# A change to a kernel

A Trainium2 kernel in raw Bass. Each change is traced through the code before it is run; then its result is given, and at the end why.

## The inputs

From the reference program:

~~~python
D_MODEL = 1024
BATCH = 1
SEQ = 256
DEPTH = 1
PLE_DIM = 256
HEAD_DIM = 64
NSA_HEADS = 8
NSA_KV_GROUPS = 2
NSA_GROUP_SIZE = NSA_HEADS // NSA_KV_GROUPS
NSA_CMP_LEN = 32
NSA_CMP_STRIDE = 16
NSA_SLC_BLOCK = 64
NSA_SLC_TOPK = 16
NSA_LOCAL_BLOCKS = 2
NSA_WINDOW = 512
DSA_HEADS = 8
IDX_HEADS = 8
IDX_DIM = 32
DSA_TOPK_MAX = 256
Q_BLOCK = 128
REL_BUCKETS = 32
REL_MAX_EXACT = 16
REL_MAX_DIST = 128
N_EXPERTS = 32
TOP_K = 4
D_FF = 1024
SWIGLU_LIMIT = 7.0
SWIGLU_ALPHA = 1.702
MOE_ROWS = 256
EPS = 1e-6
NEG_INF = -1e30
NSA_W = NSA_HEADS * HEAD_DIM
DSA_W = DSA_HEADS * HEAD_DIM
IN_SPLITS = (NSA_W, 6 * NSA_KV_GROUPS * HEAD_DIM, 3 * NSA_HEADS, DSA_W, DSA_W, DSA_W,
             IDX_HEADS * IDX_DIM, IDX_DIM, IDX_HEADS, D_MODEL, D_MODEL)
D_IN = sum(IN_SPLITS)
kernel_name = "hybrid_nsa_dsa_moe_block"
_drawn_inputs = setup_inputs
def setup_inputs(seed: int = 0) -> dict:
    key = jax.random.key(seed)
    ks = jax.random.split(key, 32)
    f32 = jnp.float32
    def nrm(k, shape, fan_in):
        return jax.random.normal(k, shape, f32) * (fan_in ** -0.5)
    def gain(k, shape):
        return 1.0 + 0.1 * jax.random.normal(k, shape, f32)
    L, dh = DEPTH, HEAD_DIM
    return {
        "x": jax.random.normal(ks[0], (BATCH, SEQ, D_MODEL), f32),
        "p": jax.random.normal(ks[1], (DEPTH, BATCH, SEQ, PLE_DIM), f32),
        "w_in": nrm(ks[2], (L, D_MODEL, D_IN), D_MODEL),
        "g_mix": gain(ks[3], (L, D_MODEL)),
        "g_q_nsa": gain(ks[4], (L, dh)),
        "g_k_nsa": gain(ks[5], (L, dh)),
        "g_q_dsa": gain(ks[6], (L, dh)),
        "g_k_dsa": gain(ks[7], (L, dh)),
        "pe_ck": 0.5 * jax.random.normal(ks[8], (L, NSA_CMP_LEN, dh), f32),
        "w_ck1": nrm(ks[9], (L, NSA_CMP_LEN, dh, dh), NSA_CMP_LEN * dh),
        "w_ck2": nrm(ks[10], (L, dh, dh), dh),
        "pe_cv": 0.5 * jax.random.normal(ks[11], (L, NSA_CMP_LEN, dh), f32),
        "w_cv1": nrm(ks[12], (L, NSA_CMP_LEN, dh, dh), NSA_CMP_LEN * dh),
        "w_cv2": nrm(ks[13], (L, dh, dh), dh),
        "w_branch_a": nrm(ks[14], (L, NSA_W, D_MODEL), NSA_W),
        "w_branch_b": nrm(ks[15], (L, DSA_W, D_MODEL), DSA_W),
        "w_out": nrm(ks[16], (L, D_MODEL, D_MODEL), D_MODEL),
        "rel_bias": 0.5 * jax.random.normal(ks[17], (REL_BUCKETS, NSA_HEADS + DSA_HEADS), f32),
        "g_ffn": gain(ks[18], (L, D_MODEL)),
        "w_router": nrm(ks[19], (L, D_MODEL, N_EXPERTS), D_MODEL),
        "b_router": 0.01 * jax.random.normal(ks[20], (L, N_EXPERTS), f32),
        "w_e1": nrm(ks[21], (L, N_EXPERTS, D_MODEL, 2 * D_FF), D_MODEL),
        "b_e1": 0.01 * jax.random.normal(ks[22], (L, N_EXPERTS, 2 * D_FF), f32),
        "w_e2": nrm(ks[23], (L, N_EXPERTS, D_FF, D_MODEL), D_FF),
        "b_e2": 0.01 * jax.random.normal(ks[24], (L, N_EXPERTS, D_MODEL), f32),
        "g_ple": gain(ks[25], (L, D_MODEL)),
        "w_ple": nrm(ks[26], (L, PLE_DIM, D_MODEL), PLE_DIM),
        "w_ple_gate": nrm(ks[27], (L, D_MODEL, D_MODEL), D_MODEL),
    }
def setup_inputs(seed=0):
    import zlib
    import numpy as np
    out = dict(_drawn_inputs(seed))
    spreads = {}
    factors = {'b_router': 2.967, 'b_e1': 8.0, 'b_e2': 8.0, 'g_ple': 3.34}
    for name, (base, spread) in spreads.items():
        noise = np.random.default_rng([zlib.crc32(name.encode()), seed]).standard_normal(out[name].shape)
        drawn = base * np.exp(spread * noise) if base else spread * noise
        out[name] = __import__('jax').numpy.asarray(drawn.astype(out[name].dtype))
    for name, factor in factors.items():
        out[name] = (out[name] * factor).astype(out[name].dtype)
    return out
~~~

## The kernel

This version passes the check below. Parts that the changes do not touch are left out, as marked.

~~~python
import math
from contextlib import ExitStack
import numpy as np
import concourse.bass as bass
from concourse import mybir
F32 = mybir.dt.float32
BF16 = mybir.dt.bfloat16
I32 = mybir.dt.int32
ALU = mybir.AluOpType
ACT = mybir.ActivationFunctionType
AX = mybir.AxisListType
P = 128
SEQ, DM = 256, 1024
TT = SEQ // P
KT = DM // P
DH, HEADS, GROUPS, HPG = 64, 8, 2, 4
CMP_LEN, CMP_STRIDE = 32, 16
NCMP = (SEQ - CMP_LEN) // CMP_STRIDE + 1
# ... lines 19 to 22 left out
NE, TOPK, DFF = 32, 4, 1024
LIMIT, ALPHA = 7.0, 1.702
EPS = 1e-6
NEG = -1e30
BLOCKED, TAKEN = -3e38, -3.4e38
PLE = 256
# ... lines 29 to 38 stand in the diff
O_NQ, O_KV, O_NG, O_DQ, O_DK, O_DV, O_IQ, O_IK, O_IW, O_GA = 0, 512, 1280, 1304, 1816, 2328, 2840, 3096, 3128, 3136
ZW = O_GA
CHUNKS = [(O_IQ, O_GA - O_IQ), (O_DQ, 512), (O_DK, 512), (O_NQ, 512), (O_KV, 512), (O_KV + 512, O_DQ - O_KV - 512),
          (O_DV, 512), (O_GA, 512), (O_GA + 512, 512), (O_GA + 1024, 512), (O_GA + 1536, 512)]
# ... lines 43 to 77 left out
def block_kernel(nc, io, out):
    ctx = ExitStack()
    with ctx:
        def sb(name, words):
            return ctx.enter_context(nc.sbuf_tensor(name, [P, words], F32))
        def sem(name):
            return ctx.enter_context(nc.semaphore(name))
        ring = sb("ring", PIECES * 4096)
        wbuf = sb("wbuf", 4 * 4096)
        xres = sb("xres", TT * DM)
        hT = sb("hT", KT * SEQ)
        gat = sb("gat", TT * 2 * DM)
        oT = sb("oT", 2 * 4 * SEQ)
        misc = sb("misc", 2000)
        ps = [ctx.enter_context(nc.psum_tensor(f"ps{b}", [P, 512], F32)) for b in range(8)]
        class Take:
            def __init__(self, t, at=0):
                self.t, self.at = t, at
            def __call__(self, *shape, parts=P, dt=F32):
                n = int(np.prod(shape))
                words = n if dt != BF16 else (n + 1) // 2
                ap = self.t[0:parts, self.at:self.at + words]
                self.at += words
                if dt != F32:
                    ap = ap.bitcast(dt)
                if len(shape) == 2:
                    ap = ap.rearrange("p (a b) -> p a b", a=shape[0])
                if len(shape) == 3:
                    ap = ap.rearrange("p (a b c) -> p a b c", a=shape[0], b=shape[1])
                assert self.at <= self.t.shape[1], (self.at, self.t.shape)
                return ap
# ... lines 109 to 115 left out
        ident, tri, ones, iota1 = m(128), m(128), m(128), m(2, 64)
# ... lines 117 to 119 left out
        wr, br = m(KT, NE), m(NE)
        rs, ssx = m(2), m(2)
        half = m(64)
        lgx, ex = m(TT, NE), m(TT, NE)
        Mb = m(TT, NE, dt=BF16)
        tri_ones = m(2, P, dt=BF16)
        top8, lg = m(TT, 8), m(TT, NE)
        sm2, cmax = m(TT, 2), m(1)
        cmaxi = m(1, dt=I32)
# ... lines 129 to 165 left out
        gffn = g0(RUN * P, parts=KT // RUN)
        tab, onehot, erow = g0(16, parts=BUCKETS + 1), g0(384, parts=BUCKETS + 1), g0(384, parts=16)
        ot0 = Take(oT)
# ... lines 169 to 172 left out
        wck1 = wbuf[:, 3 * 4096:3 * 4096 + 2048].rearrange("p (a l e) -> p a l e", a=2, l=16)
        L = ring[:, 22528:24576].rearrange("p (b h s) -> p b h s", b=4, h=2)
        hTv = hT[:, :].rearrange("p (k t) -> p k t", k=KT)
        x = xres[:, :].rearrange("p (t d) -> p t d", t=TT)
        gates = gat[:, :].rearrange("p (t n) -> p t n", t=TT)
        oTv = oT[:, :].rearrange("p (m j t) -> p m j t", m=2, j=4)
        wa = wbuf[:, 0:4096].rearrange("p (j n) -> p j n", j=4)
# ... lines 180 to 204 stand in the diff
        er_rep = nc.dram_tensor("rel_rows_repeated", [16, P, ERW], F32).ap()
        ld_const, ld_consts, ld_x, ld_xb, ld_small, ld_tab, ld_ck = (sem(n) for n in ("ld_const", "ld_consts", "ld_x", "ld_xb", "ld_small", "ld_tab", "ld_ck"))
        ld_w = [sem(f"ld_w{i}") for i in range(4)]
        ld_wab, ld_wo, ld_bias, st_er, st_rep, ld_route, ld_b1, ld_be2, ld_p, ld_ple, ld_ple_gate = (
            sem(n) for n in ("ld_wab", "ld_wo", "ld_bias", "st_er", "st_rep", "ld_route", "ld_b1", "ld_be2", "ld_p", "ld_ple", "ld_ple_gate"))
        piece = [sem(f"piece{i}") for i in range(NS)]
        gates_ready, zeroed, x_sq, x_rs, t_ps, t_ev, z_ps, z_ev = (
            sem(n) for n in ("gates_ready", "zeroed", "x_sq", "x_rs", "t_ps", "t_ev", "z_ps", "z_ev"))
        ikrep_ready, i_ps, i_rl, i_used, score_cut, selm_ready = (
            sem(n) for n in ("ikrep_ready", "i_ps", "i_rl", "i_used", "score_cut", "selm_ready"))
        n_var, n_rs, qn_ready = sem("n_var"), sem("n_rs"), sem("qn_ready")
        er_ps, er_sb = sem("er_ps"), sem("er_sb")
        zb_ready, h_ps, h_exp, hid_ready, kc_ps, kc_copied, v4_ready, kcn_ready = (
            sem(n) for n in ("zb_ready", "h_ps", "h_exp", "hid_ready", "kc_ps", "kc_copied", "v4_ready", "kcn_ready"))
        c_log, c_exp, c_ready = sem("c_log"), sem("c_exp"), sem("c_ready")
        s_ps, s_log, s_exp, s_prob, bd_ready, o_ps, o_ev = (
# ... lines 221 to 229 stand in the diff
                self.eng, self.s, self.n = eng, s, 0
            def __call__(self, ins):
                self.n += 1
                ins.then_inc(self.s, 1)
# ... lines 234 to 237 left out
        def expert_sems(tag):
            names = ("pieces_used", "s_ready", "sel_ready", "xe_ps", "xe_ready", "gc_ready", "lin_ready", "glu_ready", "sig_ready",
                     "act_ready", "at_ps", "at_ready", "wst_ps", "ws_ready", "wst_ready", "out_ready")
            return {n: sem(f"{n}_{tag}") for n in names}
        y_done, pl_ps, pl_ev, pt_ps, pt_ev = (sem(n) for n in ("y_done", "pl_ps", "pl_ev", "pt_ps", "pt_ev"))
        w1 = io["w_e1"][0].rearrange("e (q p r) n -> e q p r n", p=P, r=RUN)
        w2 = io["w_e2"][0].rearrange("e (h p r) n -> e h p r n", p=P, r=RUN2)
        first = dict(s=expert_sems("a"), piece=piece, col=0, visits=NE, pre=1)
        rest = dict(s=expert_sems("b"), piece=[sem(f"piece_b{i}") for i in range(NS)], col=NE, visits=(ROUNDS - 1) * NE, pre=0)
        def position(n):
            return n if n < PLE_AT else n + 1
# ... lines 249 to 255 stand in the diff
            else:
                eng.dma_start(slots[at].rearrange("p (r n) -> p r n", r=RUN2), w2[e, i - UP]).then_inc(signal, 16)
        def load_first(eng, n):
            eng_slot = position(n) % NS
            load(eng, n // PIECES, n % PIECES, eng_slot, piece[eng_slot])
        def rows_of(k):
            at = (k // RUN) * RUN * P + k % RUN
            return slice(at, at + RUN * P - RUN + 1, RUN)
        def expert_pe(te, a):
            s, col = a["s"], a["col"]
            mm, tr = nc.tensor.matmul, nc.tensor.transpose
            G, Lb, O, T = ps[0], ps[1], ps[2], ps[3]
            def gather(start=False):
                for k in range(KT):
                    if start and k % 4 == 0:
                        te.wait_ge(hp_ready, 3 + k // 4)
                    for t in range(TT):
                        for q in range(3):
# ... lines 274 to 284 stand in the diff
            if a is first:
                te.wait_ge(wt_ready, 1)
# ... lines 287 to 293 stand in the diff
                te.wait_ge(s["xe_ready"], it + 1)
                for i in range(UP):
                    at, landed = where(i)
                    te.wait_ge(a["piece"][at], landed)
                    for r in range(RUN):
                        k = RUN * i + r
                        for n in range(4):
                            l = mm((G, Lb)[n // 2][(n % 2) * SLOTS:(n % 2 + 1) * SLOTS, :], xeT[:, k, :],
                                   slots[at][:, r * 2 * DFF + n * 512:r * 2 * DFF + (n + 1) * 512], start=False, stop=k == KT - 1)
# ... lines 303 to 311 stand in the diff
                l.then_inc(s["wst_ps"], 1)
                te.wait_ge(s["s_ready"], it + 2)
                gather()
                te.wait_ge(s["wst_ready"], it + 2)
                te.wait_ge(s["act_ready"], it + 1)
                for j in range(4):
                    l = tr(T[:, j * P:(j + 1) * P], act[:, j:512:RUN2], ident)
                l.then_inc(s["at_ps"], 1)
                te.wait_ge(s["at_ready"], it + 1)
                te.wait_ge(s["xe_ready"], it + 2)
                for i in range(UP, PIECES):
                    at, landed = where(i)
                    te.wait_ge(a["piece"][at], landed)
                    for r in range(RUN2):
                        h = i - UP
                        for n in range(2):
                            l = mm(O[n * SLOTS:(n + 1) * SLOTS, :], actT[:, r, h * SLOTS:(h + 1) * SLOTS],
                                   slots[at][:, r * DM + n * 512:r * DM + (n + 1) * 512], start=h == 0 and r == 0, stop=h == 1 and r == RUN2 - 1)
# ... lines 330 to 346 stand in the diff
            n_max = largest(te) if a is first else None
            te.wait_ge(s["out_ready"], a["visits"] + 1)
            te.wait_ge(s["wst_ready"], a["visits"] + 1)
            scatter().then_inc(y_done, 1)
            return n_max
        def ple_pe(te):
            mm, tr = nc.tensor.matmul, nc.tensor.transpose
            te.wait_ge(ld_p, 16)
            for k in range(2):
                for t in range(TT):
                    l = tr(ps[3][:, k * SEQ + t * P:k * SEQ + (t + 1) * P], pin[:, t, k * P:(k + 1) * P], ident)
# ... lines 358 to 368 left out
        def ple_act(sc):
            sc.wait_ge(pt_ps, 1)
            nc.scalar.copy(pT, ps[3][:, :].rearrange("p (k t) -> p k t", k=2)).then_inc(pt_ev, 1)
            for i in range(4):
                sc.wait_ge(pl_ps, i + 1)
                nc.scalar.copy(pl[:, i // 2, (i % 2) * 512:(i % 2 + 1) * 512], ps[(0, 1, 3, 0)[i]][:, :]).then_inc(pl_ev, 1)
        def expert_act(sc, a):
            s = a["s"]
            if a is first:
                sc.wait_ge(s["wst_ps"], 1)
                nc.scalar.copy(wST, ps[3][:, 0:TT * P]).then_inc(s["wst_ready"], 1)
            def visit(it):
                sc.wait_ge(s["gc_ready"], it + 1)
                nc.scalar.activation(sg, gc, ACT.Sigmoid, scale=ALPHA).then_inc(s["sig_ready"], 1)
                sc.wait_ge(s["wst_ps"], it + (1 + a["pre"]))
                nc.scalar.copy(wST, ps[3][:, 0:TT * P]).then_inc(s["wst_ready"], 1)
                sc.wait_ge(s["at_ps"], it + 1)
                nc.scalar.copy(actT.rearrange("p j t -> p (j t)"), ps[3][:, :]).then_inc(s["at_ready"], 1)
                sc.wait_ge(s["pieces_used"], it * PIECES + PIECES)
                nc.scalar.copy(oe, ps[2][:, :]).then_inc(s["out_ready"], 1)
# ... lines 389 to 397 left out
        def expert_dve(ve, a):
# ... lines 399 to 404 left out
            def pick(e):
                d.tensor_copy(sel, idmod[0:96, e].to_broadcast([96, SLOTS])).then_inc(s["sel_ready"], 1)
            def take_rows():
                d.tensor_tensor(xeT, ps[2][:, :].rearrange("p (k c) -> p k c", k=KT), bc(gT[:, 16:24], SLOTS), ALU.mult).then_inc(s["xe_ready"], 1)
            if a is rest:
                d.memset(oe, 0.0).then_inc(s["out_ready"], 1)
                d.memset(wST, 0.0).then_inc(s["wst_ready"], 1)
                one_hot(slice(col, col + 1))
            if a is rest:
                ve.wait_ge(first["s"]["sel_ready"], NE + 1)
            pick(slice(0, 1))
            if a is first:
                ve.wait_ge(b1_cast, 2)
            ve.wait_ge(s["xe_ps"], 1)
            take_rows()
            with ve.Fori(0, a["visits"]) as it:
                one_hot(bass.ds(it + (col + 1), 1))
                for t in range(TT):
                    l = d.tensor_scalar(wS[:, t, :], iota1.rearrange("p a b -> p (a b)"), rank[:, t, bass.ds(it + col, 1)],
                                        Wt[:, t, bass.ds(it + col, 1)], ALU.is_equal, ALU.mult)
                l.then_inc(s["ws_ready"], 1)
                ve.wait_ge(s["pieces_used"], it * PIECES + UP)
                d.tensor_scalar(gc, ps[0][:, :], LIMIT, None, ALU.min).then_inc(s["gc_ready"], 1)
                d.tensor_scalar(lin, ps[1][:, :], LIMIT, -LIMIT, ALU.min, ALU.max).then_inc(s["lin_ready"], 1)
                ve.wait_ge(s["gc_ready"], it + 1)
                ve.wait_ge(s["lin_ready"], it + 1)
                d.scalar_tensor_tensor(lin, lin, 1.0, gc, ALU.add, ALU.mult).then_inc(s["glu_ready"], 1)
                ve.wait_ge(s["glu_ready"], it + 1)
                ve.wait_ge(s["sig_ready"], it + 1)
                d.tensor_tensor(act, lin, sg, ALU.mult).then_inc(s["act_ready"], 1)
# ... lines 435 to 442 stand in the diff
        with nc.Block() as block:
            @block.sync
            def _(sp):
                x_in = io["x"][0].rearrange("(t p) d -> p t d", p=P)
                sp.dma_start(x[:, :, 0:512], x_in[:, :, 0:512]).then_inc(ld_x, 16)
                sp.dma_start(x[:, :, 512:DM], x_in[:, :, 512:DM]).then_inc(ld_xb, 16)
                w_in = io["w_in"][0].rearrange("(k p) n -> p k n", p=P)
                for c, (o, n) in enumerate(CHUNKS):
# ... lines 451 to 459 left out
                    if c == 1:
# ... lines 461 to 470 left out
                        sp.dma_start(wr.rearrange("p (q r) n -> p q r n", r=RUN), io["w_router"][0].rearrange("(q p r) n -> p q r n", p=P, r=RUN)).then_inc(ld_route, 16)
                        sp.dma_start(br, io["b_router"].to_broadcast([P, NE])).then_inc(ld_route, 16)
# ... lines 473 to 482 left out
                for n in range(5):
                    load_first(sp, n)
                sp.wait_ge(pr_ps, 4)
# ... lines 486 to 497 stand in the diff
                        sp.wait_ge(used, PLE_AT - NS + 1)
                        sp.dma_start(wple, io["w_ple"][0].rearrange("(k p) n -> p k n", p=P)).then_inc(ld_ple, 16)
                        sp.dma_start(pin, io["p"][0, 0].rearrange("(t p) d -> p t d", p=P)).then_inc(ld_p, 16)
                    old = position(n) - NS
# ... lines 502 to 505 left out
                    load_first(sp, n)
                w_gate = io["w_ple_gate"][0].rearrange("(k p) n -> p k n", p=P)
                for i in range(2):
                    sp.wait_ge(used, position(NE * PIECES) + i - NS)
                    sp.dma_start(wple_g[i], w_gate[:, 4 * i:4 * i + 4]).then_inc(ld_ple_gate, 16)
                n_max = largest(sp)
                with sp.If(n_max > SLOTS):
                    sp.wait_ge(first["s"]["pieces_used"], NE * PIECES)
                    for i in range(PIECES):
                        load(sp, 0, i, REST_SLOTS[i], rest["piece"][REST_SLOTS[i]])
                    with sp.Fori(1, rest["visits"]) as it:
                        for i in range(PIECES):
                            sp.wait_ge(rest["s"]["pieces_used"], it * PIECES - PIECES + (i + 1))
# ... lines 519 to 525 stand in the diff
                ch = Chain(pool, pool_ch)
                g = nc.gpsimd
                ch(g.memset(half, -0.5))
                for a in (kZs, kZw):
# ... lines 530 to 537 left out
                def rsqrt(dst, src, scale, done):
                    ch(g.tensor_scalar(dst, src, scale, EPS, ALU.mult, ALU.add))
# ... lines 540 to 552 left out
                for n in range(2):
                    pool.wait_ge(n_var, n + 1)
                    rsqrt(v16, r16, 1.0 / DH, n_rs)
                    if n == 0:
                        pool.wait_ge(st_rep, 16)
                        pool.dma_start(bias, bass.AP(tensor=er_rep.tensor, offset=P - 1,
                                                     ap=[[ERW - 1, P], [P * ERW, 16], [1, SEQ]])).then_inc(ld_bias, 16)
# ... lines 560 to 571 left out
                for u in range(8):
# ... lines 573 to 577 left out
                    g.tensor_tensor(Bd[u % 2][:, :, 0:n], bias[:, 8 + 2 * j:10 + 2 * j, o:o + n], bm(selm[:, t, 0:n], 2),
                                    ALU.add).then_inc(bd_ready, 1)
                    if u == 7:
                        pool.wait_ge(n_var, 6)
                        rsqrt(ckr[0:NCMP, 0:2], ckr[0:NCMP, 2:4], 1.0 / DH, n_rs)
                for t in range(TT):
# ... lines 584 to 590 stand in the diff
                g.memset(oe[SLOTS + NE:2 * SLOTS, :], 0.0).then_inc(first["s"]["out_ready"], 1)
                pool.wait_ge(p_sq, 1)
                g.tensor_scalar(rs, ssx, 1.0 / DM, EPS, ALU.mult, ALU.add).then_inc(p_rs, 1)
                pool.wait_ge(p_rs, 1)
                g.tensor_tensor(rs, rs, half[:, 0:2], ALU.pow).then_inc(p_rs, 1)
            @block.scalar
            def _(sc):
                a = nc.scalar
                cst = io["consts"]
                sc.dma_start(ident, cst[:, 0:P]).then_inc(ld_const, 16)
# ... lines 601 to 603 left out
                def tjob(name):
# ... lines 605 to 610 left out
                    if kind == "G":
                        a.copy(gT, b[:, 0:24]).then_inc(t_ev, 1)
# ... lines 613 to 624 left out
                    elif kind in ("DQ", "NQ"):
                        q = qdT if kind == "DQ" else qaT
                        a.copy(q[:, :, tc], b[:, :].rearrange("p (j t) -> p j t", j=4)).then_inc(t_ev, 1)
                    elif kind == "DK":
                        v4 = b[:, :].rearrange("p (j t) -> p j t", j=4)
                        a.copy(kZd[0:DH, :, 0, tc], v4[0:DH])
                        a.copy(kZd[DH:P, :, 1, tc], v4[DH:P]).then_inc(t_ev, 1)
# ... lines 632 to 636 left out
                    elif kind == "R":
                        a.copy(rawT[:, :, :, tc], b[:, :].rearrange("p (a g t) -> p a g t", a=2, g=2)).then_inc(t_ev, 1)
                    elif kind == "PE":
                        a.copy(peT, b[:, 0:32].rearrange("p (a l) -> p a l", a=2)).then_inc(t_ev, 1)
# ... lines 641 to 644 left out
                    elif kind == "CS":
                        a.copy(csb, b[:, 0:2 * P].rearrange("p (t n) -> p t n", t=TT)).then_inc(t_ev, 1)
                    elif kind == "C":
                        a.copy(PcT[:, t], b[:, 0:2 * P].rearrange("p (a t) -> p a t", a=2)).then_inc(t_ev, 1)
                def stage_act(stage):
                    if stage.startswith("T:"):
                        tjob(stage)
                    elif stage == "HID":
                        sc.wait_ge(h_ps, 1)
                        a.activation(hsg, ps[7][0:DH, 0:60].rearrange("p (a n) -> p a n", a=2), ACT.Exp, scale=-1.0).then_inc(h_exp, 1)
# ... lines 655 to 661 left out
                for stage in ORDER:
                    if stage.startswith("T:"):
                        tjob(stage)
                    elif stage == "ER":
                        sc.wait_ge(er_ps, 1)
                        a.copy(erow, ps[6][0:16, 0:384]).then_inc(er_sb, 1)
# ... lines 668 to 691 left out
                def evac_p(u):
# ... lines 693 to 697 left out
                    a.copy(PT[:, u % 2, 0:2 * nb, :], ps[4 + n % 2][:, 0:2 * nb * P].rearrange("p (a t) -> p a t", t=P)).then_inc(t_ev, 1)
                def evac_o(u):
# ... lines 700 to 704 left out
                    a.copy(oTv[:, 1 if i < 8 else 0, j, t * P:(t + 1) * P], ps[6 + i % 2][:, 0:P]).then_inc(o_ev, 1)
                def late_copies(u):
                    for c, t, k in LATE_OF[u]:
                        if k == KT - 1:
# ... lines 709 to 711 left out
                            a.activation(gates[:, t, o:o + 512], ps[t][:, :], ACT.Copy, scale=rs[:, t:t + 1]).then_inc(z_ev, 1)
# ... lines 713 to 735 left out
                def merged_copy(n):
# ... lines 737 to 739 left out
                    a.copy(hTv[:, k0:k0 + 4, t * P:(t + 1) * P], ps[4 + k % 2][:, :].rearrange("p (k t) -> p k t", k=4)).then_inc(t_ev, 1)
                def x_copy(n):
                    k = NT + 4 + n
                    sc.wait_ge(t_ps, k + 1)
                    if n == 0:
                        sc.wait_ge(wo_ps, 2)
                    t, k0 = n // 2, 4 * (n % 2)
                    a.copy(xT[t][:, k0:k0 + 4, :], ps[4 + k % 2][:, :].rearrange("p (k t) -> p k t", k=4)).then_inc(t_ev, 1)
                def hi(t):
                    sc.wait_ge(f_rs, t + 1)
                    for n in range(2):
                        c = slice(n * 512, (n + 1) * 512)
                        a.activation(hp[:, 0, t, c], x[:, t, c], ACT.Copy, scale=rs[:, t:t + 1]).then_inc(h0_ready, 1)
                def mid(t):
                    for n in range(2):
                        sc.wait_ge(xr_ready, 2 * t + n + 1)
                        c = slice(n * 512, (n + 1) * 512)
                        a.copy(hp[:, 1, t, c], xr[t][:, c]).then_inc(h0_ready, 1)
# ... lines 758 to 760 left out
                for q in range(3):
                    sc.dma_start(b1f[q * NE:(q + 1) * NE, :], io["b_e1"][0]).then_inc(ld_b1, 16)
                merged_copy(3)
                def b1_part(i, rows):
                    sc.wait_ge(b1_sub, i + 2)
                    a.copy(b1p[rows], b1f[rows]).then_inc(b1_cast, 1)
# ... lines 767 to 769 left out
                b1_part(0, slice(0, 2 * NE))
                mid(0)
                x_copy(2)
                b1_part(1, slice(NE, 2 * NE))
                x_copy(3)
                hi(1)
                mid(1)
                sc.wait_ge(lg_ready, 1)
# ... lines 778 to 785 stand in the diff
                        l = a.activation(x3T[:, k, t * P:(t + 1) * P], ps[2 * t][:, k * P:(k + 1) * P], ACT.Copy, scale=gT[:, 8 + k:9 + k])
                    l.then_inc(p_act, 1)
                sc.wait_ge(p_rs, 2)
                for i, (t, n, w_) in enumerate(GATED):
                    sc.wait_ge(g_ps, i + 1)
                    if i >= 2:
                        sc.wait_ge(o_ready, i - 1)
                    a.activation(sgate[:, i % 2, 0:w_], ps[4 + i % 4][:, 0:w_], ACT.Sigmoid, scale=rs[:, t:t + 1]).then_inc(g_sig, 1)
            @block.vector
            def _(ve):
# ... lines 796 to 803 left out
                def norm_sq(n):
# ... lines 805 to 808 left out
                    d.tensor_reduce(r16[:, :, 0:h], sq[:, :, 0:h * DH].rearrange("p t (h e) -> p t h e", h=h), AX.X, ALU.add).then_inc(n_var, 1)
# ... lines 810 to 920 left out
                for u in range(NU + 2):
# ... lines 922 to 949 left out
                    if u < NU:
                        ve.wait_ge(dve_ch, top)
                        d.tensor_scalar(nmx[:, u % 4, :], mx[:, u % 4, :], -1.0, None, ALU.mult).then_inc(s_log, 1)
# ... lines 953 to 967 left out
                    if u == KEYS_AT:
# ... lines 969 to 973 left out
                        d.tensor_reduce(ckr[0:NCMP, 2:4], kcq[0:NCMP], AX.X, ALU.add).then_inc(n_var, 1)
                    if u == NORMED_AT:
                        ve.wait_ge(n_rs, 6)
                        ch(d.tensor_tensor(kcq[0:NCMP], kc, bc(ckr[0:NCMP, 0:2], DH), ALU.mult))
                        d.tensor_tensor(kcs[0:NCMP], kcq[0:NCMP], bm(gqk[0:NCMP, 1, :], 2), ALU.mult).then_inc(kcn_ready, 1)
# ... lines 979 to 982 left out
                for i in range(4):
# ... lines 984 to 988 left out
                    d.tensor_tensor(merged[:, t, n:n + 512], mtmp[:, 0, :], mtmp[:, 1, :], ALU.add).then_inc(pr_used, 1)
# ... lines 990 to 992 left out
                def b1_first():
                    ve.wait_ge(ld_b1, 48)
                    d.tensor_copy(b1p, b1f).then_inc(b1_sub, 1)
                    ve.wait_ge(b1_sub, 1)
                def b1_rest(i, rows):
                    if i:
                        ve.wait_ge(b1_cast, i)
                    d.tensor_tensor(b1f[rows], b1f[rows], b1p[rows], ALU.subtract).then_inc(b1_sub, 1)
                ve.wait_ge(ld_route, 32)
                d.tensor_tensor(wr, wr, bc(gT[:, 16:24], NE), ALU.mult).then_inc(wr_ready, 1)
                def add(i):
                    t, c = i // 2, slice((i % 2) * 512, (i % 2 + 1) * 512)
                    ve.wait_ge(wo_ps, i + 1)
                    d.tensor_tensor(x[:, t, c], ps[(i + 2) % 4][:, :], x[:, t, c], ALU.add).then_inc(x2_ready, 1)
                def square(i):
                    t, c = i // 2, slice((i % 2) * 512, (i % 2 + 1) * 512)
                    ve.wait_ge(x2_ready, i + 1)
                    l = d.tensor_tensor_reduce(out=xr[t][:, c], in0=x[:, t, c], in1=x[:, t, c], scale=1.0 / DM,
                                               scalar=EPS if i % 2 == 0 else sm2[:, t, 0:1],
                                               op0=ALU.mult, op1=ALU.add, accum_out=sm2[:, t, 0:1] if i % 2 == 0 else ssx[:, t:t + 1])
# ... lines 1013 to 1016 left out
                def remainder(t, n):
                    c = slice(n * 512, (n + 1) * 512)
                    ve.wait_ge(h0_ready, 4 * t + n + 1)
                    d.scalar_tensor_tensor(xr[t][:, c], x[:, t, c], rs[:, t:t + 1], hp[:, 0, t, c], ALU.mult, ALU.subtract).then_inc(xr_ready, 1)
                def last_part(t, n):
                    c = slice(n * 512, (n + 1) * 512)
                    ve.wait_ge(h0_ready, 4 * t + 2 + n + 1)
# ... lines 1024 to 1030 stand in the diff
                    d.tensor_scalar(Mb[:, t, :], lgx[:, t, :], (BLOCKED + TAKEN) / 2, None, ALU.is_lt).then_inc(m_ready, 1)
                add(0)
                square(0)
                add(1)
                square(1)
                b1_first()
                b1_rest(0, slice(0, 2 * NE))
                remainder(0, 0)
                remainder(0, 1)
                add(2)
                square(2)
                b1_rest(1, slice(NE, 2 * NE))
                last_part(0, 0)
                last_part(0, 1)
                add(3)
                square(3)
                choose(0)
                remainder(1, 0)
                choose(1)
# ... lines 1050 to 1056 stand in the diff
                l.then_inc(first["s"]["s_ready"], 1)
                last_part(1, 0)
                last_part(1, 1)
                for t in range(TT):
                    l = d.tensor_scalar(lgx[:, t, :], lg[:, t, :], top8[:, t, 0:1], None, ALU.subtract)
                l.then_inc(lg_ready, 1)
                ve.wait_ge(rt_exp, 1)
# ... lines 1064 to 1108 stand in the diff
                te.wait_ge(ld_const, 16 * 4)
                def tbank(n):
                    if n >= 2:
                        te.wait_ge(t_ev, n - 1)
                    return ps[4 + n % 2]
                def tjob(name):
# ... lines 1115 to 1118 left out
                    if kind == "G":
                        tr(b[:, 0:16], grow, ident[0:16, 0:16])
# ... lines 1121 to 1140 left out
                    elif kind == "R":
                        te.wait_ge(dup_ready, 1)
# ... lines 1143 to 1163 left out
                for stage in ORDER:
# ... lines 1165 to 1180 left out
                    elif stage == "ER":
                        te.wait_ge(ld_tab, 48)
                        mm(ps[6][0:16, 0:384], tab, onehot, start=True, stop=True).then_inc(er_ps, 1)
# ... lines 1184 to 1250 left out
                def late(c, t, k):
# ... lines 1252 to 1295 left out
                def w_out(i, ks=range(KT)):
# ... lines 1297 to 1300 left out
                    for k in ks:
                        l = mm(ps[(i + 2) % 4][:, :], hTv[:, k, t * P:(t + 1) * P], wo[:, k, n:n + 512], start=k == 0, stop=k == KT - 1)
                    if ks[-1] == KT - 1:
                        l.then_inc(wo_ps, 1)
                def x_rows(n):
                    te.wait_ge(x2_ready, n + 1)
                    half_rows(x, n, 4 + n, rows_of)
# ... lines 1308 to 1314 stand in the diff
                branch(1)
                branch(2)
                merged_rows(0)
                merged_rows(1)
# ... lines 1319 to 1327 left out
                w_out(2, range(3, KT))
                te.wait_ge(wr_ready, 1)
# ... lines 1330 to 1332 left out
                router(0, range(4))
                w_out(3, range(6, KT))
                router(0, range(4, KT))
# ... lines 1336 to 1355 stand in the diff
                    if i == 4:
                        te.wait_ge(g_sig, 1)
                    for k in range(KT):
                        if k % 4 == 0:
                            te.wait_ge((p_act, p_dve)[k // 4], t + 1)
                        l = mm(ps[4 + i % 4][:, 0:w_], x3T[:, k, t * P:(t + 1) * P], wple_g[k // 4][:, k % 4, n:n + w_], start=k == 0, stop=k == KT - 1)
                    l.then_inc(g_ps, 1)
# ... lines 1363 to 1403 left out
~~~

## The check

Each version is built for the chip and then run in the instruction-level simulator with its race detector on. The run must end, and the outputs must be finite and agree with the reference within bounds. A version can fail by a data race, a semaphore race, a deadlock, NaN or inf, wrong values, a read of memory that it has not written, or a refusal by the build. The simulator fills memory that was never written with NaN and refuses most reads of bytes that still belong to an earlier tile.

## Change 1, to the kernel above

~~~diff
--- before.py
+++ after.py
@@ -29,10 +29,12 @@
 SLOTS = 64
 ROUNDS = SEQ // SLOTS
 PIECES = 6
-PLE_AFTER = 12
-NS = 9
+PLE_AFTER = 15
+NS = 10
+ROUND = 5
 PLE_AT = PLE_AFTER * PIECES
-REST_SLOTS = [0, 1, 2, 3, 6, 7]
+REST_SLOTS = [0, 1, 2, 5, 6, 7]
+GATE_SLOTS = [(NE * PIECES + 1 + i) % NS for i in range(2)]
 UP = 4
 RUN = 2
 RUN2 = 4
@@ -180,25 +182,27 @@
         wb = wbuf[:, 4096:8192].rearrange("p (j n) -> p j n", j=4)
         wo = wbuf[:, 8192:16384].rearrange("p (k n) -> p k n", k=KT)
         merged, mtmp = xn, sq
-        slots = [ring[:, i * 4096:(i + 1) * 4096] for i in range(5)] + [wbuf[:, i * 4096:(i + 1) * 4096] for i in range(3)] + [ring[:, 5 * 4096:6 * 4096]]
-        wple_g = [slots[i].rearrange("p (k n) -> p k n", k=4) for i in (4, 5)]
+        slots = [ring[:, i * 4096:(i + 1) * 4096] for i in range(5)] + [wbuf[:, i * 4096:(i + 1) * 4096] for i in range(4)] + [ring[:, 5 * 4096:6 * 4096]]
+        wple_g = [slots[i].rearrange("p (k n) -> p k n", k=4) for i in GATE_SLOTS]
         ple_slot = Take(slots[PLE_AT % NS])
         wple, pin, pT = ple_slot(2, DM), ple_slot(TT, PLE), ple_slot(2, SEQ)
-        v = Take(wbuf, 12288)
-        xeT, actT, oe = v(KT, SLOTS), v(4, P), v(512)
-        wS, wST = v(TT, P), v(TT * P)
+        v = Take(xres)
+        oe, xeT = v(512), v(KT, SLOTS)
+        actT, wS, wST = v(4, P), v(TT, P), v(TT * P)
+        Wt = misc[:, P:3 * P].rearrange("p (t n) -> p t n", t=TT)
+        v = Take(oT)
+        gc, sg, lin = v(512), v(512), v(512)
+        act = lin
         rank = v(TT, ROUNDS * NE + 1)
-        Wt = v(TT, ROUNDS * NE)
-        v = Take(oT)
-        gc, sg, lin, act = v(512), v(512), v(512), v(512)
         hp = gat[:, 0:3072].bitcast(BF16).rearrange("p (q t d) -> p q t d", q=3, t=TT)
         b1p = gat[0:96, 3072:4096].bitcast(BF16)
         b1f = oT[0:96, :]
-        tmp = Take(slots[8])
+        tmp = Take(slots[NS - 1])
         xr = [tmp(DM), tmp(DM)]
         xT = [hTv[:, :, 0:P], tmp(KT, P)]
         pl = hT[:, :].rearrange("p (t d) -> p t d", t=TT)
         x3T = ring[:, 0:KT * SEQ].rearrange("p (k t) -> p k t", k=KT)
+        x3 = ring[:, KT * SEQ:KT * SEQ + TT * DM].rearrange("p (t d) -> p t d", t=TT)
         xn3, sgate = xn, sq
         ERW = 384
         er_dram = nc.dram_tensor("rel_rows", [16, ERW], F32).ap()
@@ -221,9 +225,9 @@
             sem(n) for n in ("s_ps", "s_log", "s_exp", "s_prob", "bd_ready", "o_ps", "o_ev"))
         pr_ps, pr_used, mg_ready, wo_ps, x2_ready, f_sq, f_rs = (
             sem(n) for n in ("pr_ps", "pr_used", "mg_ready", "wo_ps", "x2_ready", "f_sq", "f_rs"))
-        rt_ps, lg_ready, rt_exp, m_ready, rk_ps, wr_ready, wt_ready, hp_ready, b1_sub, b1_cast, ranks_taken, xr_ready, dup_ready, h0_ready, oe_zero = (
+        rt_ps, lg_ready, rt_exp, m_ready, rk_ps, wr_ready, wt_ready, hp_ready, b1_sub, b1_cast, ranks_taken, x2_taken, xr_ready, dup_ready, h0_ready, oe_zero = (
             sem(n) for n in ("rt_ps", "lg_ready", "rt_exp", "m_ready", "rk_ps", "wr_ready", "wt_ready",
-                             "hp_ready", "b1_sub", "b1_cast", "ranks_taken", "xr_ready", "dup_ready", "h0_ready", "oe_zero"))
+                             "hp_ready", "b1_sub", "b1_cast", "ranks_taken", "x2_taken", "xr_ready", "dup_ready", "h0_ready", "oe_zero"))
         dve_ch, pool_ch, act_ch = sem("dve_chain"), sem("pool_chain"), sem("act_chain")
         class Chain:
             def __init__(self, eng, s):
@@ -249,7 +253,7 @@
         def place(g, j, i, late):
             at = PIECES * j + i + late
             first_uses = 1 - (late and at % NS == PLE_AT % NS)
-            return at % NS, g * 32 + 16 * (at // NS + first_uses)
+            return at % NS, g * (16 * ROUND * PIECES // NS) + 16 * (at // NS + first_uses)
         def load(eng, e, i, at, signal):
             if i < UP:
                 eng.dma_start(slots[at].rearrange("p (r n) -> p r n", r=RUN), w1[e, i]).then_inc(signal, 16)
@@ -274,11 +278,11 @@
                             l = mm(O[:, k * SLOTS:(k + 1) * SLOTS], hp[:, q, t, rows_of(k)], S[:, t, :],
                                    start=t == 0 and q == 0, stop=t == TT - 1 and q == 2)
                 l.then_inc(s["xe_ps"], 1)
-            def scatter(start=False):
+            def scatter():
                 for t in range(TT):
                     for n in range(2):
                         h = slice(n * SLOTS, (n + 1) * SLOTS)
-                        l = mm(ps[4 + 2 * t + n][:, :], wST[h, t * P:(t + 1) * P], oe[h, :], start=start, stop=False, skip_group_check=True)
+                        l = mm(ps[4 + 2 * t + n][:, :], wST[h, t * P:(t + 1) * P], oe[h, :], start=False, stop=False, skip_group_check=True)
                 return l
             te.wait_ge(s["s_ready"], 1)
             gather(a is first)
@@ -287,7 +291,7 @@
                 for t in range(TT):
                     l = tr(T[:, t * P:(t + 1) * P], Wt[:, t, :], ident)
                 l.then_inc(s["wst_ps"], 1)
-            def visit(it, where, start=False):
+            def visit(it, where):
                 te.wait_ge(s["sel_ready"], it + 1)
                 for n in range(4):
                     mm((G, Lb)[n // 2][(n % 2) * SLOTS:(n % 2 + 1) * SLOTS, :], sel, b1p[:, n * 512:(n + 1) * 512], start=True, stop=False)
@@ -303,9 +307,7 @@
                     l.then_inc(s["pieces_used"], 1)
                 te.wait_ge(s["out_ready"], it + 1)
                 te.wait_ge(s["wst_ready"], it + 1)
-                if start:
-                    te.wait_ge(ranks_taken, 1)
-                scatter(start)
+                scatter()
                 te.wait_ge(s["ws_ready"], it + 1)
                 for t in range(TT):
                     l = tr(T[:, t * P:(t + 1) * P], wS[:, t, :], ident)
@@ -330,17 +332,16 @@
                     l.then_inc(s["pieces_used"], 1)
             if a is first:
                 te.wait_ge(b1_cast, 2)
-                def three(g, late, start=False):
-                    for j in range(3):
-                        visit(g * 3 + j, lambda i: place(g, j, i, late), start=start and j == 0)
-                three(0, 0, True)
-                with te.Fori(1, PLE_AFTER // 3) as g:
-                    three(g, 0)
+                def five(g, late):
+                    for j in range(ROUND):
+                        visit(g * ROUND + j, lambda i: place(g, j, i, late))
+                with te.Fori(0, PLE_AFTER // ROUND) as g:
+                    five(g, 0)
                 ple_pe(te)
-                with te.Fori(PLE_AFTER // 3, NE // 3) as g:
-                    three(g, 1)
-                for j in range(NE % 3):
-                    visit(NE - NE % 3 + j, lambda i: place(NE // 3, j, i, 1))
+                with te.Fori(PLE_AFTER // ROUND, NE // ROUND) as g:
+                    five(g, 1)
+                for j in range(NE % ROUND):
+                    visit(NE - NE % ROUND + j, lambda i: place(NE // ROUND, j, i, 1))
             else:
                 with te.Fori(0, a["visits"]) as it:
                     visit(it, lambda i: (REST_SLOTS[i], it * 16 + 16))
@@ -435,8 +436,8 @@
                 ve.wait_ge(s["xe_ps"], it + 2)
                 take_rows()
                 pick(bass.ds(it + 1, 1) if a is first else bass.ds((it + 1) % NE, 1))
-        x3_ready, p_sq, p_rs, p_ps, p_act, p_dve, g_ps, g_sig, g_used, o_ready, st_out = (
-            sem(n) for n in ("x3_ready", "p_sq", "p_rs", "p_ps", "p_act", "p_dve", "g_ps", "g_sig", "g_used", "o_ready", "st_out"))
+        x3_ready, x3_right, p_sq, p_rs, p_ps, p_act, p_dve, g_ps, g_sig, g_used, o_ready, st_out = (
+            sem(n) for n in ("x3_ready", "x3_right", "p_sq", "p_rs", "p_ps", "p_act", "p_dve", "g_ps", "g_sig", "g_used", "o_ready", "st_out"))
         def largest(eng):
             eng.wait_ge(ranks_taken, 1)
             return eng.value_load(cmaxi[0:1, 0:1], min_val=0, max_val=SEQ)
@@ -486,12 +487,15 @@
                 load_first(sp, 5)
                 load_first(sp, 6)
                 sp.wait_ge(wo_ps, 4)
+                load_first(sp, 7)
+                load_first(sp, 8)
+                sp.wait_ge(x2_taken, 1)
+                sp.wait_ge(xr_ready, 2)
                 for n in range(2):
                     sp.dma_start(oe[n * SLOTS:n * SLOTS + NE, :], io["b_e2"][0][:, n * 512:(n + 1) * 512]).then_inc(ld_be2, 16)
-                load_first(sp, 7)
                 sp.wait_ge(rt_ps, 2)
                 sp.wait_ge(hp_ready, 4)
-                load_first(sp, 8)
+                load_first(sp, 9)
                 used = first["s"]["pieces_used"]
                 for n in range(NS, NE * PIECES):
                     if n == PLE_AT:
@@ -519,7 +523,7 @@
                             load(sp, it % NE, i, REST_SLOTS[i], rest["piece"][REST_SLOTS[i]])
                 for i, (t, n, w_) in enumerate(GATED):
                     sp.wait_ge(o_ready, i + 1)
-                    sp.dma_start(out[0, t * P:(t + 1) * P, n:n + w_], x[:, t, n:n + w_]).then_inc(st_out, 16)
+                    sp.dma_start(out[0, t * P:(t + 1) * P, n:n + w_], x3[:, t, n:n + w_]).then_inc(st_out, 16)
                 sp.wait_ge(st_out, 16 * len(GATED))
             @block.gpsimd
             def _(pool):
@@ -584,7 +588,8 @@
                     pool.wait_ge(f_sq, t + 1)
                     g.tensor_tensor(rs[:, t:t + 1], ssx[:, t:t + 1], half[:, 0:1], ALU.pow).then_inc(f_rs, 1)
                     pool.wait_ge(f_rs, t + 1)
-                pool.wait_ge(wo_ps, 4)
+                pool.wait_ge(x2_taken, 1)
+                pool.wait_ge(xr_ready, 2)
                 g.memset(oe[NE:SLOTS, :], 0.0).then_inc(oe_zero, 1)
                 pool.wait_ge(ld_be2, 32)
                 pool.wait_ge(oe_zero, 1)
@@ -778,8 +783,12 @@
                 a.activation(ex, lgx, ACT.Exp).then_inc(rt_exp, 1)
                 n_max = largest(sc)
                 expert_act(sc, first)
+                sc.wait_ge(y_done, 1)
                 with sc.If(n_max > SLOTS):
                     expert_act(sc, rest)
+                    sc.wait_ge(y_done, 2)
+                for t in range(TT):
+                    a.copy(x3[:, t, 512:DM], ps[5 + 2 * t][:, :]).then_inc(x3_right, 1)
                 for t in range(TT):
                     sc.wait_ge(p_ps, 2 * t + 1)
                     for k in range(4):
@@ -1024,7 +1033,7 @@
                     d.tensor_tensor(hp[:, 2, t, c], xr[t][:, c], hp[:, 1, t, c], ALU.subtract).then_inc(hp_ready, 1)
                 def choose(t):
                     ve.wait_ge(rt_ps, t + 1)
-                    ch(d.scalar_tensor_tensor(lg[:, t, :], ps[6 + t][:, 0:NE], rs[:, t:t + 1], br, ALU.mult, ALU.add))
+                    ch(d.scalar_tensor_tensor(lg[:, t, :], ps[2 + t][:, 0:NE], rs[:, t:t + 1], br, ALU.mult, ALU.add))
                     ch(d.max(top8[:, t, :], lg[:, t, :]))
                     ch(d.memset(top8[:, t, TOPK:8], -TAKEN))
                     ch(d.match_replace(lgx[:, t, :], top8[:, t, :], lg[:, t, :], TAKEN))
@@ -1050,7 +1059,7 @@
                 remainder(1, 1)
                 ve.wait_ge(m_ready, 2)
                 ve.wait_ge(rk_ps, 1)
-                ch(d.scalar_tensor_tensor(rank[:, :, 0:NE], ps[7][:, P:P + TT * NE].rearrange("p (t e) -> p t e", t=TT), 1.0, Mb, ALU.add, ALU.mult))
+                ch(d.scalar_tensor_tensor(rank[:, :, 0:NE], ps[0][:, 0:TT * NE].rearrange("p (t e) -> p t e", t=TT), 1.0, Mb, ALU.add, ALU.mult))
                 i1 = iota1[:, 0, :]
                 for t in range(TT):
                     l = d.tensor_scalar(S[:, t, :], i1, rank[:, t, 0:1], None, ALU.is_equal)
@@ -1064,45 +1073,43 @@
                 ch(d.tensor_tensor(ex, ex, Mb, ALU.mult))
                 ch(d.tensor_reduce(sm2[:, :, 0], ex, AX.X, ALU.add))
                 ch(d.reciprocal(sm2[:, :, 1], sm2[:, :, 0]))
+                ve.wait_ge(rk_ps, 2)
+                ch(d.tensor_reduce(cmax, ps[3][:, 0:NE], AX.X, ALU.max))
+                d.tensor_copy(cmaxi, cmax).then_inc(ranks_taken, 1)
                 for t in range(TT):
                     l = d.tensor_scalar(Wt[:, t, :].rearrange("p (r e) -> p r e", r=ROUNDS), bm(ex[:, t, :], ROUNDS), sm2[:, t, 1:2], None, ALU.mult)
                 l.then_inc(wt_ready, 1)
                 for t in range(TT):
                     for r in range(1, ROUNDS):
-                        d.tensor_scalar(rank[:, t, r * NE:(r + 1) * NE], rank[:, t, 0:NE], float(-SLOTS * r), None, ALU.add)
-                ve.wait_ge(rk_ps, 2)
-                ch(d.tensor_reduce(cmax, ps[6][:, P:P + NE], AX.X, ALU.max))
-                d.tensor_copy(cmaxi, cmax).then_inc(ranks_taken, 1)
-                ve.wait_ge(ranks_taken, 1)
+                        l = d.tensor_scalar(rank[:, t, r * NE:(r + 1) * NE], rank[:, t, 0:NE], float(-SLOTS * r), None, ALU.add)
+                ch(l)
                 expert_dve(ve, first)
                 n_max = largest(ve)
                 ve.wait_ge(y_done, 1)
                 with ve.If(n_max > SLOTS):
                     expert_dve(ve, rest)
                     ve.wait_ge(y_done, 2)
-                def add_y(i):
-                    t, n = i // 2, (i % 2) * 512
-                    d.tensor_tensor(x[:, t, n:n + 512], x[:, t, n:n + 512], ps[4 + i][:, :], ALU.add).then_inc(x3_ready, 1)
+                def take_y(t):
+                    d.tensor_copy(x3[:, t, 0:512], ps[4 + 2 * t][:, :]).then_inc(x3_ready, 1)
                 def gained(t):
                     ve.wait_ge(p_ps, 2 * t + 2)
                     d.tensor_tensor(x3T[:, 4:KT, t * P:(t + 1) * P], ps[2 * t + 1][:, :].rearrange("p (k t) -> p k t", k=4),
                                     bc(gT[:, 12:16], P), ALU.mult).then_inc(p_dve, 1)
-                add_y(0)
-                add_y(1)
-                add_y(2)
+                take_y(0)
+                take_y(1)
                 gained(0)
-                add_y(3)
                 gained(1)
-                ve.wait_ge(x3_ready, 4)
-                for t in range(TT):
-                    l = d.tensor_tensor_reduce(out=xn3[:, t, :], in0=x[:, t, :], in1=x[:, t, :], scale=1.0, scalar=0.0,
+                ve.wait_ge(x3_ready, 2)
+                ve.wait_ge(x3_right, 2)
+                for t in range(TT):
+                    l = d.tensor_tensor_reduce(out=xn3[:, t, :], in0=x3[:, t, :], in1=x3[:, t, :], scale=1.0, scalar=0.0,
                                                op0=ALU.mult, op1=ALU.add, accum_out=ssx[:, t:t + 1])
                 l.then_inc(p_sq, 1)
                 for i, (t, n, w_) in enumerate(GATED):
                     ve.wait_ge(g_sig, i + 1)
                     d.tensor_tensor(sgate[:, i % 2, 0:w_], sgate[:, i % 2, 0:w_], pl[:, t, n:n + w_], ALU.mult).then_inc(g_used, 1)
                     ve.wait_ge(g_used, i + 1)
-                    d.tensor_tensor(x[:, t, n:n + w_], x[:, t, n:n + w_], sgate[:, i % 2, 0:w_], ALU.add).then_inc(o_ready, 1)
+                    d.tensor_tensor(x3[:, t, n:n + w_], x3[:, t, n:n + w_], sgate[:, i % 2, 0:w_], ALU.add).then_inc(o_ready, 1)
             @block.tensor
             def _(te):
                 mm, tr = nc.tensor.matmul, nc.tensor.transpose
@@ -1308,7 +1315,7 @@
                 def router(t, ks):
                     te.wait_ge(t_ev, NT + 4 + 2 * t + (ks[-1] // 4 + 1))
                     for k in ks:
-                        l = mm(ps[6 + t][:, 0:NE], xT[t][:, k, :], wr[:, k, :], start=k == 0, stop=k == KT - 1)
+                        l = mm(ps[2 + t][:, 0:NE], xT[t][:, k, :], wr[:, k, :], start=k == 0, stop=k == KT - 1)
                     if ks[-1] == KT - 1:
                         l.then_inc(rt_ps, 1)
                 branch(0)
@@ -1336,20 +1343,26 @@
                 x_rows(3)
                 router(1, range(4))
                 router(1, range(4, KT))
+                def take_x2(t):
+                    for n in range(2):
+                        l = mm(ps[4 + 2 * t + n][:, :], ident, x[:, t, n * 512:(n + 1) * 512], start=True, stop=False, skip_group_check=True)
+                    l.then_inc(x2_taken, 1)
+                take_x2(0)
                 te.wait_ge(m_ready, 2)
-                rk = ps[7][:, P:P + 2 * NE]
+                rk = ps[0][:, 0:2 * NE]
                 mm(rk[:, 0:2 * NE], tri_ones[:, 0, :], Mb.rearrange("p t e -> p (t e)"), start=True, stop=False, skip_group_check=True)
                 mm(rk[:, NE:2 * NE], tri_ones[:, 1, :], Mb[:, 0, :], start=False, stop=True, skip_group_check=True).then_inc(rk_ps, 1)
                 for t in range(TT):
-                    l = mm(ps[6][:, P:P + NE], tri_ones[:, 1, :], Mb[:, t, :], start=t == 0, stop=t == TT - 1)
+                    l = mm(ps[3][:, 0:NE], tri_ones[:, 1, :], Mb[:, t, :], start=t == 0, stop=t == TT - 1)
                 l.then_inc(rk_ps, 1)
+                take_x2(1)
                 n_max = expert_pe(te, first)
                 with te.If(n_max > SLOTS):
                     expert_pe(te, rest)
                 def x3_rows(t, m_):
-                    te.wait_ge(x3_ready, 2 * t + m_ + 1)
+                    te.wait_ge((x3_ready, x3_right)[m_], t + 1)
                     for k in range(4):
-                        l = tr(ps[2 * t + m_][:, k * P:(k + 1) * P], x[:, t, (4 * m_ + k) * P:(4 * m_ + k + 1) * P], ident)
+                        l = tr(ps[2 * t + m_][:, k * P:(k + 1) * P], x3[:, t, (4 * m_ + k) * P:(4 * m_ + k + 1) * P], ident)
                     l.then_inc(p_ps, 1)
                 def gate(i):
                     t, n, w_ = GATED[i]
~~~

### Trace

1. The diff, hunk by hunk.
 - Constants: NS 9→10, PLE_AFTER 12→15, ROUND=5, new REST_SLOTS and GATE_SLOTS.
 - Layout: slot 8 is `wbuf` words 12288-16383 and slot 9 is `ring` piece 5. `oe`, `xeT`, `actT`, `wS`, `wST` go into `xres`; `Wt` into `misc[:, P:3*P]`; `rank` into `oT`; `act = lin`; `x3` is new in `ring`.
 - Semaphores `x2_taken` and `x3_right` are new; `place` has a new stride.
 - Scatter and visit lose `start` and the `ranks_taken` wait; loops run by five.
 - SP and Pool get new waits before `oe`; outputs leave from `x3`.
 - ACT copies the right halves of `x3`; DVE takes the left halves.
 - Router goes to ps[2+t], ranks to ps[0], counts to ps[3]; PE seeds banks 4-7 by `take_x2`.

2. Slot arithmetic. 30 positions per trip over 10 slots are 3 uses, and 16*5*6//10 = 48 = 16*3.
 - g=0, j=0, i=0: slot 0, landed 16, its first load.
 - g=1, j=2, i=3: at=15, position 45, slot 5, landed 48+32=80; positions 5, 15, 25, 35, 45 are five loads.
 - After the PLE, g=3, j=0, i=0: at=1, position 91, slot 1, landed 144+16=160, ten loads.
 - Position 100: at=10, slot 0, `first_uses`=0, landed 144+16=160; position 90 was counted on other semaphores, so ten loads is right.
 - Last: `place(6, 1, 5, 1)` gives at=12, position 192, slot 2, 288+32=320, twenty loads (2..192).
 Fori(0,3) is visits 0-14, Fori(3,6) is 15-29, the tail 30 and 31. Counts agree.

3. PLE and gate slots. PLE_AT=90 is slot 0; SP waits `used` ≥ 81, so piece 80 has been read. `position(192)`=193, so gates go to positions 193 and 194, slots 3 and 4, matching GATE_SLOTS. The waits are 183 and 184; position 183 is piece 182, the 183rd use. REST_SLOTS avoids 3 and 4. Lines 502-505, which handle `old`, and 389-397 are left out.

4. First loads into the new slots. Does piece 8 overwrite something live in wbuf 12288? `wo` covers 8192-16383 and its last reader is `w_out(3)`; SP waits `wo_ps` 4 first. The former tenants have all moved. Slot 9 holds `xr` and `xT[1]`; `rt_ps` 2 and `hp_ready` 4 cover the router and `last_part`.

5. Tenants of `xres`. `oe` 0-511, `xeT` 512-1023, `actT` 1024-1535, `wS` 1536-1791, `wST` 1792-2047: exactly 2048 words.
 Who still reads x[:,0] when `oe` is filled? PE `x_rows` and `take_x2(0)` end by `x2_taken` 1. `hi(0)` on ACT reads it, but `remainder(0, n)` waits `h0_ready` n+1, and `xr_ready` 2 means both remainders are done. The squares precede them on DVE. SP and Pool wait for both. DMA rows 0-31 and 64-95 and memset rows 32-63 and 96-127 are disjoint, covering every row of `oe`.

6. The other half. `take_rows` and `wS` follow `xe_ps` 1, signalled by a gather issued after `take_x2(1)`; the Trainium skill's TensorE page says matmuls start and complete in program order, so the seed has read x by then. DVE has passed `remainder(1, 1)`, hence `hi(1)`. ACT writes `wST` after `wst_ps` 1, which follows `wt_ready` and `take_x2(1)`. `actT` is later still. No reader is left.

7. `rank` in oT words 1536-1793 lies under `b1f = oT[0:96, :]`. The `b1_cast` 2 wait stands only in `expert_dve`, after the first rank write. Can ACT still be reading b1f? ACT issues `b1_part(1)`, `x_copy(3)`, `hi(1)`. DVE's `remainder(1, 0)` waits `h0_ready` 5, which only `hi(1)` supplies, and it stands ahead of the rank write. The skill's PSUM page gives ScalarE as strict FIFO, so the read is over. A second path runs through `x_copy(3)`, `router(1)`, `m_ready` and `rk_ps`. `gc` keeps its `b1_cast` wait. Rank column 128, read only at the end of the rest loop, holds finite old bytes and feeds an unused gather. Closed by the `h0_ready` wait.

8. `Wt` in misc 128-383. The printed takes put `tri` and `ones` after `ident`; lines 109-115, where the base would be set, are left out. `tri_ones` is its own buffer, consumed before `rk_ps` 2, and DVE writes Wt after that wait. No printed line reads tri or ones later.

9. PSUM moves. `w_out` uses ps[2], ps[3], ps[0], ps[1] for i=0..3. Router 0 into ps[2] waits `t_ev` of `x_copy(0)`, which needed `x2_ready` 1, so `add(0)` has read ps[2]. Router 1 into ps[3] follows `x_rows(3)`, hence all adds. Ranks into ps[0] likewise. The count into ps[3] follows `m_ready` 2, so `choose(1)` is done. `gather` into ps[2] follows `s_ready`; the Wt transposes into ps[3] follow `wt_ready`, which now stands after the `cmax` reduction; the first visit writes ps[0] after the rank read.

10. Seeds. `router(1)` has waited `t_ev` NT+8, so ACT has finished with banks 4 and 5. Banks 6 and 7 no longer hold router or rank data, so the removed `ranks_taken` wait has nothing left to guard there. `start=True` over 512 columns and 128 partitions sets every bit; no later printed start touches banks 4-7, so each scatter adds to x. The PLE uses banks 0, 1 and 3.

11. `act = lin`. Does DVE overwrite `lin` while PE transposes it? The next `lin` write waits `pieces_used` (it)*6+4, and those up pieces follow the previous transposes on PE. The product is elementwise in place after `glu_ready`. Fine.

12. Tail. `x3T` and `x3` fill slot 0, words 0-4095; its last reads precede `y_done`. ACT copies ps[5], ps[7] while DVE copies ps[4], ps[6]: separate banks. x3_rows waits the matching semaphore per half. Gate 0 into ps[4] needs `p_act` 1 and `p_dve` 1, behind all four copies. The squares wait both halves. With the rest branch, ACT enters after `y_done` 1, which PE gives without it, then waits 2.

13. Start-up cycle? PE reaches `take_x2(0)` and both `rk_ps` increments without SP's new waits; DVE's `rk_ps` 2 wait precedes `wt_ready`, but PE signals it before waiting `wt_ready`. No cycle. Four more semaphores stay below the 256 on the core, of which some are reserved, by the printed names.

14. Nothing found fails. The riskiest new access is `rank` over `b1f`, closed by `h0_ready` 5 behind `b1_part(1)`. The residue is the left-out lines about misc and the PLE waits. The forecast is a pass.

Verdict before the run: it passes the check (chance of passing: 85 in 100).

### Result

The version passed the check. It also gave the right result on a Trainium2 chip.

## Why change 1 passed

A near version failed with a data race:

~~~text
RaceCondition: Single-core race (core 0)
READ(misc) without proper synchronization with prior op WRITE(misc) which is DVE instruction #419, but this READ is only synchronized with DVE instructions through #418.
Prior Instruction I-1888 : DVE TensorScalarPtr out=[dt.float32@misc_set+128:[[2000, 128], [1, 128]]] in=[dt.float32@misc_set+1245:[[2000, 128], [0, 4], [1, 32]], dt.float32@misc_set+1550:[[2000, 128], [1, 1]]] op0=AluOpType.mult reverse0=False op1=AluOpType.bypass reverse1=False apply_transpose=False is_tensor_scalar_addr=False is_scalar_tensor_tensor=False is_tensor_tensor_scan=False negate_second_output=False 
[cut]
~~~

From that version to this one:

~~~diff
--- before.py
+++ after.py
@@ -1082,6 +1082,6 @@
                 for t in range(TT):
                     for r in range(1, ROUNDS):
-                        d.tensor_scalar(rank[:, t, r * NE:(r + 1) * NE], rank[:, t, 0:NE], float(-SLOTS * r), None, ALU.add)
-                ve.wait_ge(ranks_taken, 1)
+                        l = d.tensor_scalar(rank[:, t, r * NE:(r + 1) * NE], rank[:, t, 0:NE], float(-SLOTS * r), None, ALU.add)
+                ch(l)
                 expert_dve(ve, first)
                 n_max = largest(ve)
~~~

The fragile place is VectorE reading back its own `Wt`. In `expert_dve`, `wS` takes `Wt[:, t, bass.ds(it + col, 1)]` as a per-partition scalar. The last printed wait before it on the first visit, `xe_ps` 1, comes from a gather that PE issues before waiting `wt_ready`, so it orders nothing about `Wt`.

Before the change, `tensor_copy(cmaxi, cmax)` came after the `Wt` and `rank` writes, so `ve.wait_ge(ranks_taken, 1)` covered both. The change moves that copy ahead of them. The near version kept the old wait, which then stopped just ahead of the first `Wt` write and covered none of the `Wt` and later `rank` writes. The message gives a write at `misc_set+128`, the `Wt[:, 0, :]` write, as DVE #419, with the reader ordered only through #418, likely the `cmaxi` copy. The message does not name the reader; likely it is the `wS` instruction, since PE's transposes wait `wt_ready`.

Here `l = d.tensor_scalar(rank...` and `ch(l)` chain on the last of the six later `rank` writes, behind both `Wt` writes. The wait inside `Chain` is in left-out lines; the differing run supports it.

The deciding rule is the message's, and the Trainium skill's VectorE page agrees: with no explicit drain between, a VectorE read-after-write needs a semaphore. That page also says one intervening DVE op removed the stale read it measured, so harm from the near version on a chip is not shown.

The trace in hindsight. The pass was reached without the decisive check: no step asks what orders VectorE's own reads of `Wt` and the widened `rank` after the `ranks_taken` wait goes. Step 8 treats only the former tenants of the `Wt` words, and step 14 names `rank` over `b1f` instead.

False words:
- Step 10, "no later printed start touches banks 4-7": `gate` writes `ps[4 + i % 4]` with `start=k == 0`, after the scatters.
- Step 12, "Gate 0 into ps[4] needs p_act 1 and p_dve 1": the first four matmuls wait only `p_act`; `p_dve` is waited at k=4.
- Step 7, "The `b1_cast` 2 wait stands only in `expert_dve`": `expert_pe` has `te.wait_ge(b1_cast, 2)` as well; for VectorE alone the words hold.

The slot counts recount correctly. Steps 3 and 8 rested on left-out lines about `old` and the misc base; the pass settles both for the simulator, and the chip gave the right result.

To carry over. When a change moves the instruction whose semaphore a later wait names, list every write that the wait used to cover, same-engine VectorE writes read back as scalars included, and find the wait that covers each now.
